# A change to a kernel

A Trainium2 kernel in raw Bass. Each change is traced through the code before it is run; then its result is given, and at the end why.

## The inputs

From the reference program:

~~~python
D_MODEL = 1024
BATCH = 1
SEQ = 128
DEPTH = 1
DEC_BATCH = 1
DEC_SEQ = 512
PAST_LEN = 128
GRID_W = 64
EPS = 1e-6
POOL_WIDTH = 256
POOL_GROUPS = 4
POOL_WINDOWS = (2, 4, 8, 16)
HYENA_WIDTH = 256
HYENA_BANDS = 16
HYENA_EMB = 1 + 2 * HYENA_BANDS
HYENA_FFN = 64
SCONV_WIDTH = 256
NA_HEADS = 8
NA_HEAD_DIM = 64
NA_WIDTH = NA_HEADS * NA_HEAD_DIM
NA_ROWS = 8
NA_COLS = 16
QBLK_COLS = 16
KBLK_COLS = 32
CTX_QBLK = 128
N_BRANCH = 4
IN_WIDTH = POOL_WIDTH + 3 * HYENA_WIDTH + 3 * SCONV_WIDTH + 3 * NA_WIDTH
MOE_GROUPS = 4
MOE_EXPERTS_PER_GROUP = 8
MOE_TOP_K = 2
MOE_D_FF = 256
kernel_name = 'hybrid_dit_step'
~~~

The reference program's inputs, by name, type and shape:

~~~text
x_prompt: float32 [1, 128, 1024]
x_sample: float32 [1, 512, 1024]
cache_k: float32 [1, 1, 128, 8, 64]
cache_v: float32 [1, 1, 128, 8, 64]
c: float32 [1, 1024]
c_ctx: float32 [1024]
w_ada: float32 [1, 1024, 6144]
b_ada: float32 [1, 6144]
norm_mix: float32 [1, 1024]
w_in: float32 [1, 1024, 3328]
w_gate: float32 [1, 1024, 4096]
b_gate: float32 [1, 4096]
pool_w: float32 [1, 4, 64, 64]
pool_scale: float32 [1, 256]
hyena_conv: float32 [1, 3, 768]
hyena_f1: float32 [1, 33, 64]
hyena_fb1: float32 [1, 64]
hyena_f2: float32 [1, 64, 64]
hyena_fb2: float32 [1, 64]
hyena_f3: float32 [1, 64, 256]
hyena_freq: float32 [1, 64]
hyena_decay: float32 [1, 256]
hyena_bias: float32 [1, 256]
sconv_w: float32 [1, 3, 256]
na_rpb: float32 [1, 8, 15, 31]
w_br_a: float32 [1, 256, 1024]
w_br_b: float32 [1, 256, 1024]
w_br_c: float32 [1, 256, 1024]
w_br_d: float32 [1, 512, 1024]
w_out: float32 [1, 1024, 1024]
norm_ffn: float32 [1, 1024]
w_route_group: float32 [1, 1024, 4]
b_route_group: float32 [1, 4]
w_route_exp: float32 [1, 4, 1024, 8]
b_route_exp: float32 [1, 4, 8]
w_e_gate: float32 [1, 4, 8, 1024, 256]
w_e_up: float32 [1, 4, 8, 1024, 256]
w_e_down: float32 [1, 4, 8, 256, 1024]
norm_final: float32 [1024]
~~~

## The kernel

This version passes the check below. Parts that the changes do not touch are left out, as marked.

~~~python
from contextlib import ExitStack
import numpy as np
import concourse.bass as bass
from concourse import mybir
F32 = mybir.dt.float32
U32 = mybir.dt.uint32
I32 = mybir.dt.int32
ALU = mybir.AluOpType
ACT = mybir.ActivationFunctionType
AX = mybir.AxisListType
P = 128
D = 1024
KD = D // P
TC, TL = 128, 512
T = TC + TL
NT = T // P
GRID_W = 64
HEADS, HD = 8, 64
NG, NE, FF = 4, 8, 256
EXPERTS = NG * NE
# ... lines 21 to 26 left out
WPAD = LPAD + TL + PAD
NBL, NBC = 3 * TL // 4, 3 * TC // 4
# ... lines 29 to 33 left out
BIAS0 = (256, 0, 0, 448)
TAB = 640
CHUNK = [[(64, 128, 1), (0, 64, 4)], [(0, 128, 1), (128, 128, 2)], [(0, 128, 2), (128, 128, 3)],
         [(0, 128, 3), (128, 64, 5)]]
CAP = 64
HD2 = D // 2
BLOCKS = -(-T // CAP)
# ... lines 41 to 61 stand in the diff
END = {pos: n for n, (at, b) in enumerate(BLOCK) for pos in at}
LATE = 4
W0 = 384
CW_ = 256
CHUNKS = [256, 512, 768, 1024, 1280, 1536, 0, 1792, 2048, 2304, 2560, 2816, 3072]
V_CHUNKS = (11, 12)
CHUNK_OF = {at // P + i: c for c, at in enumerate(CHUNKS) if c < 11 for i in range(2)}
# ... lines 69 to 72 left out
GPAIRS = list(range(2 * NT, len(BRANCHES) * KD, 2))
# ... lines 74 to 76 left out
    at, out = 0, {}
    for name, n in items:
        out[name] = (at, at + n)
        at += n
    out["_"] = (0, at)
    return out
# ... lines 83 to 89 stand in the diff
    f = np.float32
    blob = np.zeros((P, CB["_"][1]), f)
    def put(name, v):
        blob[:v.shape[0], CB[name][0]:CB[name][1]] = v
    i = np.arange(P)
    put("ident", np.eye(P))
    put("ones", np.ones((P, P)))
    put("before", i[:, None] < i[None, :])
    dist = np.concatenate([np.abs(np.arange(TC) - TC // 2) / (TC / 2), np.abs(np.arange(TL) - TL // 2) / (TL / 2)])
    put("negdist", -dist.reshape(NT, P).T)
    put("gid", np.tile(np.arange(NG) - 64.0, (P, 1)))
    put("eid", np.tile(np.arange(NE) - 64.0, (P, 1)))
    put("slot0", np.tile(np.arange(EXPERTS) * float(LIST), (P, 1)))
# ... lines 103 to 106 left out
    edge = np.ones((P, 2, 4, PAD))
    for s, L in enumerate((TC, TL)):
        for side in range(2):
            t = np.arange(PAD) + side * (L - PAD)
# ... lines 111 to 114 left out
    put("eps", np.full((P, 1), EPS))
    put("thr", np.tile(np.maximum(CAP * np.arange(BLOCKS), HALFCAP) * 1.0, (P, 1)))
    e, b = i[:32, None], np.arange(BLOCKS)[None, :]
    put("blk", np.stack([e + 0 * b, e * LIST + b * CAP], 2).reshape(32, -1))
    put("iota", np.tile(np.arange(NOV), (P, 1)))
    put("place", np.tile(np.arange(2 * CAP), (P, 1)))
# ... lines 121 to 130 stand in the diff
        a = 2 * np.pi * ((2 * np.arange(n // 2)[None, :] + 1) * np.arange(n)[:, None] % (2 * n)) / (2 * n)
        fwd = np.concatenate([np.cos(a[:L]), -np.sin(a[:L])], 1)
        b = a[L // 2:L // 2 + L].T * 1.0
        inv = np.concatenate([np.cos(b), -np.sin(b)], 0) * (2.0 / n)
        return fwd.astype(f), inv.astype(f)
    fl, il = odd_dft(TL)
# ... lines 137 to 142 left out
    def embed(L):
        t = np.arange(L, dtype=f)
# ... lines 145 to 150 left out
    def window(block, pieces):
        q = QC * block + i[:, None] % QC
        first = np.clip(q - 8, 0, GRID_W - 16)
        k = np.concatenate([np.tile(at + np.arange(n), GR) for at, n in pieces])[None, :]
        return np.where((k >= first) & (k < first + 16), 0.0, NEG)
# ... lines 156 to 158 left out
def make_steps():
# ... lines 160 to 167 left out
    for b in range(len(BRANCHES)):
        for dj in range(KD):
# ... lines 170 to 173 left out
            if n == 4 * NT:
                s += [("br",) + divmod(n - 1, KD)] + rows_turned
# ... lines 176 to 193 left out
            if not (att and paired):
                s += [("br", b, dj)]
            elif n > GPAIRS[0]:
                s += [("br",) + divmod(n - 1, KD)]
            if att:
                s += [("O", n)]
            n += 1
            if (b, dj) == (3, 5):
# ... lines 202 to 212 stand in the diff
STEPS = make_steps()
AT = {s: n for n, s in enumerate(STEPS)}
assert len(AT) == len(STEPS)
def loads_of(step):
    k = step[0]
    if k == "ada":
# ... lines 219 to 233 left out
    if k == "br":
# ... lines 235 to 238 left out
RING, HELD = 4, 2
SLOTF = 2048
# ... lines 241 to 244 left out
LOADS = list(LAST.items())
# ... lines 246 to 248 left out
for _name, _last in LOADS:
    _held = is_held(_name)
    _n = sum(is_held(x) == _held for x in PLACE)
    _slot = RING + _n % HELD if _held else _n % RING
# ... lines 253 to 258 left out
def build(nc, I, O):
    with ExitStack() as ctx:
        def sb(name, n, parts=P, dt=F32):
            return ctx.enter_context(nc.sbuf_tensor(name, [parts, n], dt))
        def sem(name):
            return ctx.enter_context(nc.semaphore(name))
# ... lines 265 to 274 left out
        RA = sb("hT_region", KD * T)
        RR = sb("ring_region", (RING + HELD) * SLOTF)
        RY = sb("mixer_region", 6 * T)
        RQ = sb("qkv_region", 12 * T)
        RP = sb("padded_region", 8 * WPAD)
        RD = sb("dft_region", 8 * NBL + 2 * NBC + 6 * TL + 2 * TC)
        RB = sb("bias_region", 1792)
        RH = sb("hyena_region", 8800)
        def c_(name, parts=P):
            return cb[0:parts, CB[name][0]:CB[name][1]]
        def v_(name):
            return colv[:, CV[name][0]:CV[name][1]]
        ident = c_("ident")
        hT = RA[:, :].rearrange("p (k t) -> p k t", k=KD)
        ring = [RR[:, SLOTF * s:SLOTF * (s + 1)] for s in range(RING + HELD)]
# ... lines 290 to 328 left out
        bias = [RB[:, TAB * h:TAB * (h + 1)] if h < 2 else RH[:, TAB * (h - 2):TAB * (h - 1)] for h in range(HEADS)]
        hb = 6 * TAB
        raw = [RQ[:, 256 * h:256 * (h + 1)] if h < 2 else RH[:, hb + 1536 + 256 * (h % 2):hb + 1792 + 256 * (h % 2)]
               for h in range(HEADS)]
        RW = [RQ[:, 512:512 + TAB], RH[:, hb + 2048:hb + 2048 + TAB]]
        ckr = RH[:, hb:hb + 512]
        cvr = RH[:, hb + 512:hb + 1024]
        ckT = RH[:, hb + 1024:hb + 1536].rearrange("p (j t) -> p j t", j=4)
        s_sb = RP[:, 0:2 * T].rearrange("p (i t) -> p i t", i=2)
        pT = RP[:, 2 * T:2 * T + 6 * P].rearrange("p (i k q) -> p i k q", i=2, k=3)
        vtile = [vrow[:, t, :] for t in range(4)] + [vrow[0:64, 4, :], RP[0:64, 2 * T + 6 * P:2 * T + 6 * P + HEADS * HD]]
        gate = RP[:, 4 * T:6 * T].rearrange("p (i t) -> p i t", i=2)
        gtmp = RP[:, 6 * T:7 * T]
        orow = RP[:, 7 * T:7 * T + P]
        krow = RP[:, 7 * T + P:7 * T + P + 512]
        rowb = RH[:, 0:8 * D].rearrange("p (i d) -> p i d", i=8)
        h2row = RY[:, 0:2 * D].rearrange("p (i d) -> p i d", i=2)
        junk = RY[:, 2 * D:3 * D]
# ... lines 347 to 349 left out
        wroute = RP[:, 0:KD * 36].rearrange("p (k n) -> p k n", k=KD)
        rbias = RP[:, 288:324]
        wscaled = RY[:, 3072:3648].rearrange("p (i k n) -> p i k n", i=2, k=KD)
        shifted = RY[:, 3648:3720].rearrange("p (i n) -> p i n", i=2)
        products = RY[:, 0:576].rearrange("p (i n k) -> p i n k", i=2, k=KD)
        shift_sums = RY[:, 576:648]
        lg = RP[:, 324:504].rearrange("p (t n) -> p t n", t=NT)
        b0 = 504
        def take(n):
            nonlocal b0
            b0 += n
            return RP[:, b0 - n:b0]
        m32 = take(160).rearrange("p (t g e) -> p t g e", t=NT, g=NG)
# ... lines 363 to 377 left out
        idx = [RB[:, EXPERTS * b:EXPERTS * (b + 1)] for b in range(2)]
        idxo = RB[:, 64:66]
        slotu = RB[:, 70:80]
        idsel = RB[:, 128:448].rearrange("p (n e) -> p n e", e=EXPERTS)
        ranked = RB[:, 448:608].rearrange("p (t e) -> p t e", e=EXPERTS)
        early = RB[0:EXPERTS, 1640:1640 + 2 * CAP]
        ssq_first, ssq_part = small[:, 55:60], small[:, 60:65]
        idxT = RB[0:EXPERTS, 1056:1568]
        idx_pair = RB[:, 608:608 + PAIRED // 2]
        perm = RB[0:EXPERTS, 736:768]
        keys = RB[0:EXPERTS, 768:800]
# ... lines 389 to 395 stand in the diff
        signed = take(2 * NT)
        ROWCOLS = 2 * EXPERTS + PAIRED // 2
        wsize, wprompt = take(ROWCOLS + 1), take(ROWCOLS + 1)
        wfurther = take(1)
        held = RR[:, RING * SLOTF:(RING + HELD) * SLOTF]
        quarter = KD // 2 * HALF
        T4s = [RQ[:, 1152:1152 + quarter], RP[:, 2560:2560 + quarter]]
        Tx = [[(held[:, quarter * i:quarter * (i + 1)] if i < 3 else T4s[late]).rearrange("p (k t) -> p k t", k=KD // 2)
               for i in range(4)] for late in range(2)]
        Sx = [[x[:, 512 * i:512 * (i + 1)].rearrange("p (k m) -> p k m", k=KD // 2) for i in range(3)]
              for x in (RQ[:, 2432:2432 + 1536], RP[:, 0:1536])]
        kept = [[x[:, HALF * i:HALF * (i + 1)] for i in range(2)] for x in (RQ[:, 3968:3968 + 640], RP[:, 3840:3840 + 640])]
        Tg = [[x.rearrange("p (k t) -> p k t", k=KD // 2) for x in
               (RB[:, 0:quarter], RH[:, 0:quarter], RH[:, hb + 1536:hb + 1536 + quarter],
                RH[:, hb + 1536 + quarter:hb + 1536 + 2 * quarter])],
              [x1[:, 0:5, :].rearrange("p t d -> p (t d)")[:, quarter * i:quarter * (i + 1)]
               .rearrange("p (k t) -> p k t", k=KD // 2) for i in range(4)]]
        Sg = [[x.rearrange("p (k m) -> p k m", k=KD // 2) for x in (RD[:, 5120:5632], RD[:, 5632:6144], last)]
              for last in (RY[:, 0:512], RP[:, 1760:2272])]
        kept_g = [[x[:, HALF * i:HALF * (i + 1)] for i in range(2)] for x in (RY[:, 512:1152], RP[:, 4480:5120])]
# ... lines 416 to 421 left out
        B11, B12, B21, B22 = [hT[:, KD // 2 * k:KD // 2 * (k + 1), HALF * h:HALF * (h + 1)] for k in range(2)
# ... lines 423 to 444 left out
        hid_d = nc.dram_tensor("h2_pairs", [NPAIR, D], F32, kind="Internal").ap()
        out_d = nc.dram_tensor("moe_pairs", [NPAIR, D], F32, kind="Internal").ap()
# ... lines 447 to 450 left out
        psum_full = [sem(f"psum_full{i}") for i in range(4)]
        psum_free = [sem(f"psum_free{i}") for i in range(4)]
        ring_full = [sem(f"ring_full{i}") for i in range(RING + HELD)]
        blob_in, vecs_in, x_in, filt_in, dft_in, cache_in, bias01_in, pw_in, route_in, nfin_in = (
            sem(n) for n in ("blob_in", "vecs_in", "x_in", "filt_in", "dft_in", "cache_in", "bias01_in",
                             "pw_in", "route_in", "nfin_in"))
        shift_ready, shift_done = sem("router_shift_products"), sem("router_shift_done")
        raw_out = [sem(f"mod_sums_out{h}") for h in range(2)]
        raw_in, brows_in, rows_made = sem("mod_sums_in"), sem("row_biases_in"), sem("mod_rows_made")
        rows_out, rows_in, list_init, list_out, places_done, perm_done = (
            sem(n) for n in ("rows_out", "rows_in", "list_init", "list_out", "places_done", "perm_done"))
        rpb_out, cond_in, ada_summed = sem("rpb_out"), sem("cond_in"), sem("modulation_summed")
        win_in, val_out, val_in = sem("window_in"), sem("values_out"), sem("values_in")
        h2_out = [sem(f"h2_out{i}") for i in range(2)]
        bias_in = [sem(f"bias_in{i}") for i in range(2)]
        x_again, kv_out, y_out = sem("x_again"), sem("kv_out"), sem("y_out")
        dve_own, act_own, pool_own = sem("dve_own"), sem("act_own"), sem("pool_own")
        (vec_done, scT_done, ssq_done, rms_done, xn_done, mod1_done, modulated, ident_in, rows_cleared, sin_in, sin_out, env_done, filt_done,
         abs_done, conv_done, u_done, hs_done, ysp_done, ya_pooled, yb_done, yc_done, padded_read, bias_ready01,
         bias_ready, exp_in, exp_out, merged_add, orow_done, mod_done, x1_done, ssq2_done, rms2_done,
         h2a_done, h2_done, gexp_in, gexp_out, mask_done, slots_done, flags_done, sel_done, list_ready) = (
            sem(n) for n in ("vec_done", "scT_done", "ssq_done", "rms_done", "xn_done", "mod1_done", "modulated", "ident_in", "rows_cleared", "sin_in",
# ... lines 473 to 476 left out
                             "mask_done", "slots_done", "flags_done", "sel_done", "list_ready"))
        def ps(step):
            return pair_ps[AT[step] % 4]
        def computed(eng, step):
            eng.wait_ge(psum_full[AT[step] % 4], AT[step] // 4 + 1)
        def drained(eng, step):
            eng.wait_ge(psum_free[AT[step] % 4], AT[step] // 4 + 1)
        def frees(ins, step):
            ins.then_inc(psum_free[AT[step] % 4], 1)
# ... lines 486 to 489 left out
        class Own:
            def __init__(self, eng, s):
                self.eng, self.s, self.n = eng, s, 0
            def put(self, ins):
                self.n += 1
                ins.then_inc(self.s, 1)
            def wait(self):
                self.eng.wait_ge(self.s, self.n)
# ... lines 498 to 507 stand in the diff
        BUFS = 4
        USES = [len(range(u, NBLK, BUFS)) for u in range(BUFS)]
        xg = [RY[:, HD2 * i:HD2 * (i + 1)] for i in range(BUFS)]
        sil, hid, hidT = ([RY[:, 2 * D + P * (2 * n + i):2 * D + P * (2 * n + i + 1)] for i in range(2)]
                          for n in range(3))
        xgT = [RP[:, 2 * D + HD2 * i:2 * D + HD2 * (i + 1)].rearrange("p (k h b) -> p k h b", k=4, h=2)
               for i in range(2)]
        yg = [RP[:, 3 * D + HD2 * i:3 * D + HD2 * (i + 1)] for i in range(BUFS)]
        w_full = [sem(f"expert_weights{i}") for i in range(SETS)]
        wd_full = [sem(f"expert_second_weights{i}") for i in range(SETS)]
        xg_full = [sem(f"gathered{i}") for i in range(BUFS)]
        y_sent = [sem(f"scattered{i}") for i in range(BUFS)]
        xT_full, xT_free, gu_full, gu_free, dn_full, dn_free, sil_done, ht_full, ht_free, ids_ready = (
            sem(n) for n in ("moe_x_turned", "moe_x_drained", "moe_up_full", "moe_up_free", "moe_down_full",
                             "moe_down_free", "moe_silu_done", "moe_hidden_turned", "moe_hidden_drained",
                             "expert_ids_ready"))
        scatters_done, pool_steps = sem("scatters_done"), sem("pool_steps")
        input_sums, weight_sums, product_kept = (
            sem(n) for n in ("input_sums", "weight_sums", "product_kept"))
        x_rest = sem("x_again_latent")
        g_input_sums, g_weight_sums, g_kept, gate_mixed, gate_ready = (
            sem(n) for n in ("gate_input_sums", "gate_weight_sums", "gate_product_kept", "gates_mixed", "gates_ready"))
        flags_counted, further_turned = sem("further_counted"), sem("further_listed")
        FC_PS, FL_PS = pair_ps[2][:, 2 * P:3 * P], pair_ps[2][:, HD2 + 2 * P:HD2 + 3 * P]
        ov_idx_in, ov_idx_ready = sem("further_idx_in"), sem("further_idx_ready")
        ov_w = sem("further_weights")
        MX, MG, MH, MD = ([pair_ps[n][:, HD2 * i:HD2 * (i + 1)] for i in range(2)] for n in range(4))
        fin_d = [RR[:, 2 * D * i:2 * D * (i + 1)].rearrange("p (s d) -> p s d", s=2) for i in range(NT)]
        fin_in = [sem(f"pair_rows_in{t}") for t in range(NT)]
# ... lines 537 to 542 stand in the diff
            return eng.value_load(ovi[0:1, 2 * NOV:2 * NOV + 1].bitcast(I32), min_val=0, max_val=NOV)
        @block.sync
        def _(sp):
            w_in, w_gate, w_out, w_ada = I["w_in"][0], I["w_gate"][0], I["w_out"][0], I["w_ada"][0]
            sp.dma_start(cb[:, 0:P], I["blob"][:, 0:P]).then_inc(ident_in, 16)
            sp.dma_start(cb[:, P:], I["blob"][:, P:]).then_inc(blob_in, 16)
            sp.dma_start(xrow[:, 0, :], I["x_prompt"][0]).then_inc(x_in, 16)
            sp.dma_start(xrow[:, 1:NT, :], I["x_sample"][0].rearrange("(t p) d -> p t d", p=P)).then_inc(x_in, 16)
            for name, _ in LOADS:
                at_slot, _, reader = PLACE[name]
                if reader:
                    computed(sp, reader)
                slot, landed = ring[at_slot], ring_full[at_slot]
                if name[0] in ("branch", "wout"):
                    src = w_out if name[0] == "wout" else [I["w_br_a"], I["w_br_c"], I["w_br_b"], I["w_br_d"]][name[1]][0]
                    at = 2 * P * name[-1]
                    sp.dma_start(slot.rearrange("p (k n) -> p k n", k=2),
                                 src[at:at + 2 * P, :].rearrange("(k p) n -> p k n", p=P)
                                 ).then_inc(landed, 16)
                else:
# ... lines 563 to 566 left out
                    else:
                        src, at = w_gate, D * BRANCHES[name[1]][1] + CW_ * name[2]
                    sp.dma_start(slot.rearrange("p (k n) -> p k n", k=KD),
                                 src[:, at:at + CW_].rearrange("(k p) n -> p k n", p=P)
                                 ).then_inc(landed, 16)
            computed(sp, ("gq", GPAIRS[-1]))
            sp.dma_start(x1[:, 0, :], I["x_prompt"][0]).then_inc(x_again, 16)
            sp.dma_start(x1[:, 1:NT, :], I["x_sample"][0].rearrange("(t p) d -> p t d", p=P)).then_inc(x_rest, 16)
# ... lines 575 to 577 left out
            def load_one(dst, src, e, done):
                sp.dma_start(dst, src[e] if isinstance(e, int) else
                             src[bass.ds(e, 1)].rearrange("a p k n -> (a p) k n")).then_inc(done, 16)
            def load_up(e, s, done):
                load_one(wsets[s][0][:, 0], wg, e, done)
                load_one(wsets[s][0][:, 1], wu, e, done)
            def load_down(e, s, done):
                for f in range(2):
                    src = wd[e][:, f, :] if isinstance(e, int) else wd[bass.ds(e, 1)].rearrange("a p k n -> (a p) k n")[:, f, :]
                    sp.dma_start(wsets[s][2][f], src).then_inc(done, 16)
# ... lines 588 to 604 stand in the diff
                sp.wait_ge(gu_full, END[pos - SETS] + 1)
                load_up(e, pos % SETS, w_full[pos % SETS])
                if pos > SETS:
                    sp.wait_ge(dn_full, END[pos - 1 - SETS] + 1)
                    load_down(before, (pos - 1) % SETS, wd_full[(pos - 1) % SETS])
                before = e
            sp.wait_ge(dn_full, END[EXPERTS - 1 - SETS] + 1)
            load_down(before, (EXPERTS - 1) % SETS, wd_full[(EXPERTS - 1) % SETS])
            n = n_further(sp)
            sp.wait_ge(dn_full, NBLK)
            with sp.If(n > 0):
                with sp.Fori(0, n) as i:
                    sp.wait_ge(dn_full, NBLK + i)
                    e = sp.value_load(ovi[0:1, bass.ds(i, 1)].bitcast(I32), min_val=0, max_val=EXPERTS - 1)
                    load_up(e, 0, ov_w)
                    load_down(e, 0, ov_w)
            sp.wait_ge(scatters_done, 1)
            for t in range(NT):
                for s in range(2):
                    sp.dma_start(fin_d[t][:, s, :], out_d[s * T + t * P:s * T + (t + 1) * P, :]
                                 ).then_inc(fin_in[t], 16)
            for t in range(NT):
                sp.wait_ge(fin_done, t + 1)
                dst = O[0][0] if t == 0 else O[1][0][(t - 1) * P:t * P, :]
                sp.dma_start(dst, x1[:, t, :]).then_inc(y_out, 16)
            sp.wait_ge(y_out, 16 * NT)
            sp.wait_ge(kv_out, 32)
        @block.gpsimd
        def _(pool):
            own = Own(pool, pool_own)
            own.put(pool.memset(vrows[0], 0.0))
            own.put(pool.memset(pwb[:], 0.0))
# ... lines 637 to 661 left out
            pool.dma_start(RD[:, :], I["dft"]).then_inc(dft_in, 16)
# ... lines 663 to 750 left out
            for b in range(1, 4):
# ... lines 752 to 754 left out
                for dj in range(KD):
                    drained(pool, ("br", b, dj))
# ... lines 757 to 803 left out
            with pool.If(n > 0):
                for i in range(2 * NT):
                    pool.indirect_dma_start(list_d, bass.IndirectOffsetOnAxis(ap=slotu[:, i:i + 1].bitcast(U32), axis=0),
                                            c_("pair")[:, i:i + 1], None).then_inc(list_out, 16)
# ... lines 808 to 811 left out
                with pool.Fori(0, n) as i:
                    at = pool.value_load(ovi[0:1, bass.ds(i + NOV, 1)].bitcast(I32), min_val=0,
                                         max_val=EXPERTS * LIST - CAP)
# ... lines 815 to 828 left out
        def _(act):
            own = Own(act, act_own)
            act.dma_start(vrows[1][0:8, :], I["c_ctx"].rearrange("(r c) -> r c", c=P)).then_inc(cond_in, 16)
            act.dma_start(vrows[1][8:16, :], I["c"][0].rearrange("(r c) -> r c", c=P)).then_inc(cond_in, 16)
            def squares():
# ... lines 834 to 838 left out
                own.wait()
                act.activation(rms, ssq, ACT.Sqrt, bias=c_("eps"), scale=1.0 / D).then_inc(rms_done, 1)
# ... lines 841 to 854 left out
            for st in STEPS:
                k = st[0]
                if k == "cond":
# ... lines 858 to 860 left out
                    own.wait()
# ... lines 862 to 939 left out
                elif k == "gate":
# ... lines 941 to 945 left out
                    if n >= 2:
                        drained(act, ("br", (n - 2) // KD, (n - 2) % KD))
# ... lines 948 to 977 left out
                elif k == "oa":
# ... lines 979 to 982 left out
                    own.link(act.activation(junk[:, 0:HD2], x1[:, t, 0:HD2], ACT.Square, accum_out=ssq_first[:, t:t + 1]))
                    own.put(act.activation(ssq_part[:, t:t + 1], ssq_first[:, t:t + 1], ACT.Identity, bias=c_("eps"),
                                           scale=1.0 / D))
                elif k == "ob":
                    t = st[1]
                    act.wait_ge(x1_done, 2 * t + 2)
                    own.link(act.activation(junk[:, HD2:D], x1[:, t, HD2:D], ACT.Square, accum_out=ssq[:, t:t + 1]))
                    act.activation(rms[:, t:t + 1], ssq[:, t:t + 1], ACT.Sqrt, bias=ssq_part[:, t:t + 1], scale=1.0 / D
                                   ).then_inc(ssq2_done, 1)
# ... lines 992 to 998 stand in the diff
                    act.activation(gx[1], gx[0], ACT.Exp)
                    act.activation(r5[4], r5[3], ACT.Exp).then_inc(gexp_out, 1)
            def turned(n, u):
                act.wait_ge(xT_full, n + 1)
                if not isinstance(n, int) or n >= 2:
                    act.wait_ge(gu_full, n - 1)
# ... lines 1005 to 1020 left out
            for t in range(NT):
                act.wait_ge(fin_sq, t + 1)
                own.link(act.activation(junk, x1[:, t, :], ACT.Square, accum_out=ssq[:, t:t + 1]))
                act.activation(rms[:, t:t + 1], ssq[:, t:t + 1], ACT.Sqrt, bias=c_("eps"), scale=1.0 / D
                               ).then_inc(fin_rms, 1)
        @block.vector
        def _(dve):
            own = Own(dve, dve_own)
            link, put = own.link, own.put
            ts, tt, stt = dve.tensor_scalar, dve.tensor_tensor, dve.scalar_tensor_tensor
            dve.memset(RB[:, 0:32 * KD], 0.0).then_inc(rows_cleared, 1)
            put(dve.memset(RP[:, :], 0.0))
            def normalise():
                dve.wait_ge(rms_done, 1)
                link(dve.reciprocal(rstd, rms))
                for t in range(NT):
                    ts(xrow[:, t, :], xrow[:, t, :], rstd[:, t:t + 1], None, ALU.mult).then_inc(xn_done, 1)
            def conv3(dst, src, w):
                n = WPAD - 2 * PAD
                link(ts(dst[:, PAD:PAD + n], src[:, PAD - 1:PAD - 1 + n], w[0], None, ALU.mult))
                link(stt(dst[:, PAD:PAD + n], src[:, PAD:PAD + n], w[1], dst[:, PAD:PAD + n], ALU.mult, ALU.add))
                return stt(dst[:, PAD:PAD + n], src[:, PAD + 1:PAD + 1 + n], w[2], dst[:, PAD:PAD + n], ALU.mult,
# ... lines 1043 to 1045 left out
            def sine_argument(n, st):
# ... lines 1047 to 1051 left out
                frees(ts(x, ps(st)[0:64, W0:1024], fb, fr, ALU.add, ALU.mult), st)
                drained(dve, st)
                magic = 1.5 * 2 ** 23
                link(ts(q, x, 1 / (2 * np.pi), magic, ALU.mult, ALU.add))
                link(ts(q, q, magic, None, ALU.subtract))
                c1 = 6.28125
                c2 = float(np.float32(np.round((2 * np.pi - c1) * 2 ** 21) / 2 ** 21))
# ... lines 1059 to 1062 left out
                ts(x, x, lim, -lim, ALU.min, ALU.max).then_inc(sin_in, 1)
# ... lines 1064 to 1085 left out
            def pool_mixer(j):
# ... lines 1087 to 1104 left out
                own.wait()
# ... lines 1106 to 1119 left out
            def spread(t, h, a, b):
# ... lines 1121 to 1124 left out
                own.wait()
                return tt(to, columns(a), columns(b), ALU.add)
            def combine(st):
# ... lines 1128 to 1131 left out
                if k == "p" and t in PAIRS:
                    if t == 14:
                        dve.wait_ge(bias_ready01, 2)
                    dve.wait_ge(product_kept, PAIRS.index(t) + 1)
# ... lines 1136 to 1149 left out
            def router_products():
# ... lines 1151 to 1156 left out
                own.wait()
                dve.tensor_reduce(shift_sums, products.rearrange("p i n k -> p (i n) k"), AX.X, ALU.add).then_inc(shift_ready, 1)
# ... lines 1159 to 1163 left out
            def route(t):
# ... lines 1165 to 1184 left out
                tt(m32[:, t], sel[:, 0, t], sel[:, 1, t], ALU.add).then_inc(mask_done, 1)
                dve.wait_ge(mask_done, t + 1)
# ... lines 1187 to 1191 left out
            def pair_weights():
# ... lines 1193 to 1210 left out
                own.wait()
                dve.sem_inc(weights_ready, 1)
            def lists(t):
# ... lines 1214 to 1224 left out
                own.wait()
# ... lines 1226 to 1245 left out
            def hyena_out(c):
# ... lines 1247 to 1254 left out
                own.wait()
# ... lines 1256 to 1329 left out
            def mix_gates(st):
# ... lines 1331 to 1335 left out
                if k == "gp":
                    dve.wait_ge(g_kept, GPAIRS.index(n) + 1)
# ... lines 1338 to 1342 left out
                elif k == "gn":
# ... lines 1344 to 1347 left out
                    own.wait()
                    frees(tt(s, left, s, ALU.add), st)
                else:
                    drained(dve, ("gn", n))
                    put(tt(two[:, 0:HALF], left, s, ALU.add))
                    own.wait()
# ... lines 1354 to 1356 left out
            def later_modulation():
# ... lines 1358 to 1361 left out
                stt(mrows[scale], mrows[scale], 1.0, nrows[scale], ALU.add, ALU.mult).then_inc(rows_made, 1)
            def sum_half(c, h):
# ... lines 1364 to 1369 left out
                for kt in range(KD):
                    for kind in range(2):
                        if kt == 0:
                            own.wait()
                            put(ts(sums[kind], w[:, 0, :], sc[:, kind, 0:1], None, ALU.mult))
                        else:
                            dve.wait_ge(dve_own, own.n - 1)
                            put(stt(sums[kind], w[:, kt, :], sc[:, kind, kt:kt + 1], sums[kind], ALU.mult, ALU.add))
                own.wait()
# ... lines 1379 to 1389 left out
            for st in STEPS:
# ... lines 1391 to 1393 left out
                elif k == "f3":
# ... lines 1395 to 1402 left out
                    stt(env[:, ts_:ts_ + n, :], f, -1.0, f, ALU.mult, ALU.max).then_inc(abs_done, 1)
# ... lines 1404 to 1491 left out
                elif k == "br":
# ... lines 1493 to 1502 left out
                elif k == "shift":
# ... lines 1504 to 1508 left out
                    own.wait()
# ... lines 1510 to 1529 left out
                elif k == "route":
                    route(st[1])
                elif k == "pos":
                    if st[1] == 0:
                        put(dve.memset(idxT[:, 2 * P:4 * P], 0.0))
                    lists(st[1])
                    if st[1] < NT - 1:
                        normal_rows(st[1] + 1)
                elif k == "early":
# ... lines 1539 to 1549 stand in the diff
                    link(dve.tensor_reduce(rank, keys, AX.X, ALU.add))
                    ts(perm, c_("ranks", 32), rank, None, ALU.is_equal).then_inc(perm_done, 1)
                elif k == "ids":
                    computed(dve, st)
                    frees(dve.tensor_copy(expert_ids.bitcast(I32), ps(st)[0:1, 0:EXPERTS]), st)
                    drained(dve, st)
                    dve.sem_inc(ids_ready, 1)
                elif k == "blocks":
                    computed(dve, st)
                    for b in range(2):
                        at = slice(CAP * b, CAP * (b + 1))
                        put(tt(idxT[:, P * b:P * (b + 1)].rearrange("e (h j) -> e h j", h=2),
                               *(x.unsqueeze(1).to_broadcast([EXPERTS, 2, CAP]) for x in
# ... lines 1563 to 1569 left out
                    own.wait()
                    frees(ins, st)
                elif k == "wlist":
# ... lines 1573 to 1575 left out
                    for b in range(2):
                        put(dve.tensor_copy(idxT[:, P * b:P * (b + 1)].rearrange("e (h j) -> e h j", h=2),
                                            ps(st)[0:EXPERTS, CAP * b:CAP * (b + 1)].unsqueeze(1)
                                            .to_broadcast([EXPERTS, 2, CAP])))
# ... lines 1580 to 1585 left out
                    own.wait()
                    frees(ins, st)
                elif k == "wperm":
                    computed(dve, st)
                    link(ts(wprompt[:, 0:ROWCOLS], ps(st)[:, 0:ROWCOLS], -1.0, None, ALU.mult))
                    link(tt(wsize[:, 0:ROWCOLS], ps(st)[:, 0:ROWCOLS], wprompt[:, 0:ROWCOLS], ALU.max))
                    ins = ts(wprompt[:, 0:ROWCOLS], ps(st)[:, 0:ROWCOLS], 0.0, None, ALU.is_lt)
                    own.wait()
                    frees(ins, st)
                elif k == "perm":
                    computed(dve, st)
                    put(ts(idx_pair.bitcast(U32), ps(st)[:, 2 * EXPERTS:2 * EXPERTS + PAIRED // 2], 2.0, c_("half"),
                           ALU.mult, ALU.add))
                    for b in range(2):
                        ins = ts(idx[b].bitcast(U32), ps(st)[:, EXPERTS * b:EXPERTS * (b + 1)], 2.0, c_("half"),
                                 ALU.mult, ALU.add)
                        if b == 0:
# ... lines 1603 to 1609 stand in the diff
            link(tt(opening, narrow, paired, ALU.add))
            dve.tensor_reduce(cnt[0:32, 0:1], fl5[0:32, 0:BLOCKS], AX.X, ALU.add).then_inc(flags_done, 1)
            dve.wait_ge(h2_done, NT)
            for h in range(2):
                at, half = slice(CAP * h, CAP * (h + 1)), slice(HD2 * h, HD2 * (h + 1))
                put(dve.tensor_copy(mod_latent[at], rowb[at, 1, half]))
                put(tt(mod_more[at], rowb[at, 0, half], rowb[at, 1, half], ALU.subtract))
            own.wait()
            def count_further():
                dve.wait_ge(flags_counted, 1)
                nb = BLOCKS
                link(stt(cnt[0:32, 1:2], FC_PS[0:32, 0:1], -2.0, opening, ALU.add, ALU.add))
                put(dve.tensor_copy(ovr[0:1, 2 * NOV:2 * NOV + 1], FC_PS[0:1, 8:9]))
                for b in range(nb):
                    link(ts(ovs[0:32, NOV * b:NOV * (b + 1)], c_("iota", 32), float(b), cnt[0:32, 1:2],
                            ALU.subtract, ALU.is_equal))
                    ts(ovs[0:32, NOV * b:NOV * (b + 1)], ovs[0:32, NOV * b:NOV * (b + 1)], fl5[0:32, b:b + 1],
                       None, ALU.mult).then_inc(sel_done, 1)
            def list_further():
                dve.wait_ge(further_turned, 1)
                link(dve.tensor_copy(ovr[0:1, 0:2 * NOV], FL_PS[0:1, 16:16 + 2 * NOV]))
                dve.tensor_copy(ovi[0:1, :].bitcast(I32), ovr[0:1, :]).then_inc(list_ready, 1)
            def pair_slots():
                for s, sel in enumerate((selA, selB)):
                    sel3 = sel.rearrange("p t g e -> p t (g e)")
                    link(tt(ranked, sel3, c_("slot0").unsqueeze(1).to_broadcast([P, NT, EXPERTS]), ALU.mult))
                    link(dve.tensor_reduce(slotf[:, NT * s:NT * (s + 1)], ranked, AX.X, ALU.add))
# ... lines 1637 to 1648 left out
            def result(n, b, u, sent, col):
                stt(mod_of[u], mod_more, wprompt[:, col:col + 1], mod_latent, ALU.mult, ALU.add).then_inc(mod_made, 1)
# ... lines 1651 to 1654 left out
                stt(yg[b], MD[u], wsize[:, col:col + 1], mod_of[u], ALU.mult, ALU.mult).then_inc(dn_free, 1)
            def result_of(n):
                at, b = BLOCK[n]
                col = 2 * EXPERTS + (at[0] - FIRST) // EVERY if len(at) == 2 else EXPERTS * b + at[0]
# ... lines 1659 to 1672 left out
            with dve.If(n > 0):
                with dve.Fori(0, n) as i:
# ... lines 1675 to 1679 left out
                    stt(wsize[:, ROWCOLS:ROWCOLS + 1], wfurther, -1.0, wfurther, ALU.mult, ALU.max).then_inc(further_weighed, 1)
                    ts(wprompt[:, ROWCOLS:ROWCOLS + 1], wfurther, 0.0, None, ALU.is_lt).then_inc(further_weighed, 1)
# ... lines 1682 to 1684 left out
            for n in range(NT + 1):
# ... lines 1686 to 1691 left out
                if n:
# ... lines 1693 to 1695 left out
                    stt(x1[:, t, :], x1[:, t, :], rstd[:, t:t + 1], fin_n, ALU.mult, ALU.mult).then_inc(fin_done, 1)
        @block.tensor
        def _(pe):
            mm = pe.matmul
# ... lines 1700 to 1708 left out
            def p_pair(k, t, w):
# ... lines 1710 to 1716 left out
                if k == "pm":
                    pe.wait_ge(weight_sums, PAIRS.index(t) + 1)
# ... lines 1719 to 1743 left out
            def attention_s(m):
# ... lines 1745 to 1747 left out
                keys = kT[a:a + HD, j, 0:TC] if t == 0 else ckT[a:a + HD, j, :]
# ... lines 1749 to 1753 left out
            for n, st in enumerate(STEPS):
# ... lines 1755 to 1892 left out
                elif k in ("gp", "gm", "gn", "gq"):
# ... lines 1894 to 1902 left out
                    elif k == "gm":
                        pe.wait_ge(g_weight_sums, GPAIRS.index(n_) + 1)
# ... lines 1905 to 1914 left out
                elif k == "gate":
# ... lines 1916 to 1918 left out
                    for kt in range(KD):
                        ins = wide(p_, w[:, kt, at:at + P], hT[:, kt, :], kt == 0, kt == KD - 1)
                elif k == "br":
# ... lines 1922 to 1932 left out
                    for i in range(kb):
# ... lines 1934 to 1939 left out
                        else:
                            mm(p_[:, W0:W0 + TC], w[:, i % 2, at], src[:, 0:TC], start=(i == 0), stop=(i == kb - 1))
                            ins = mm(p_[:, W0 + TC:1024], w[:, i % 2, at],
# ... lines 1943 to 1947 left out
                elif k == "shift":
                    pe.wait_ge(shift_ready, 1)
                    ins = mm(p_[:, 0:72], c_("ones"), shift_sums, start=True, stop=True)
# ... lines 1951 to 1959 left out
                    for i in range(4):
                        kt = 4 * half + i
                        ins = turn(p_[:, P * i:P * (i + 1)], x1[:, t, P * kt:P * (kt + 1)])
                elif k == "route":
                    t = st[1]
                    drained(pe, ("shift",))
# ... lines 1966 to 1973 stand in the diff
                    for i in range(2):
                        mm(p_[0:EXPERTS, 0:1], total[i], c_("ones")[:, 0:1], start=(i == 0), stop=(i == 1))
                    for i in range(2):
                        ins = mm(p_[0:EXPERTS, 32:64], c_("ones")[:, 0:EXPERTS], total[i], start=(i == 0), stop=(i == 1))
                elif k == "pos":
                    t = st[1]
                    pe.wait_ge(mask_done, t + 1)
                    ins = mm(p_[:, 0:EXPERTS], c_("before"), m32[:, t].rearrange("p g e -> p (g e)"), start=True,
                             stop=(t == 0))
                    if t:
                        ins = mm(p_[:, 0:EXPERTS], c_("ones"), cum[:, t], start=False, stop=True)
                elif k == "early":
                    pe.wait_ge(places_done, NT - 1)
                    for i, at in enumerate(NT * s + t for s in range(2) for t in range(NT - 1)):
                        ins = mm(p_[0:EXPERTS, 0:2 * CAP], idsel[:, at, :], atplace[:, at, :], start=(i == 0),
                                 stop=(i == 2 * NT - 3))
                elif k == "ids":
                    pe.wait_ge(perm_done, 1)
                    ins = mm(p_[0:1, 0:EXPERTS], c_("blk", 32).rearrange("p (b i) -> p b i", i=2)[:, 0, 0:1], perm,
                             start=True, stop=True)
                elif k == "blocks":
                    pe.wait_ge(places_done, NT)
                    drained(pe, ("early",))
                    for s in range(2):
                        ins = mm(p_[0:EXPERTS, 0:2 * CAP], idsel[:, NT * s + NT - 1, :], atplace[:, NT * s + NT - 1, :],
                                 start=(s == 0), stop=(s == 1))
                elif k == "wlist":
                    pe.wait_ge(weights_ready, 1)
                    for i in range(2 * NT):
                        ins = mm(p_[0:EXPERTS, 0:2 * CAP], idsel[:, i, :], atplace[:, i, :], start=(i == 0),
                                 stop=(i == 2 * NT - 1))
                elif k in ("perm", "wperm"):
                    drained(pe, ("blocks",) if k == "perm" else ("wlist",))
                    for b in range(2):
                        ins = mm(p_[:, EXPERTS * b:EXPERTS * (b + 1)],
                                 idxT[:, P * b:P * (b + 1)], perm,
                                 start=True, stop=True)
                    for b in range(2):
                        ins = mm(p_[:, 2 * EXPERTS:2 * EXPERTS + PAIRED // 2], idxT[:, P * (2 + b):P * (3 + b)],
                                 perm[:, FIRST + b:FIRST + b + EVERY * (PAIRED // 2 - 1) + 1:EVERY], start=(b == 0),
# ... lines 2014 to 2017 left out
            def count_further():
                pe.wait_ge(flags_done, 1)
                mm(FC_PS[0:32, 0:1], c_("before")[0:32, 0:32], cnt[0:32, 0:1], start=True, stop=True)
                mm(FC_PS[0:1, 8:9], cnt[0:32, 0:1], c_("ones")[0:32, 0:1], start=True, stop=True).then_inc(flags_counted, 1)
            def list_further():
                nb = BLOCKS
                pe.wait_ge(sel_done, nb)
                ids = c_("blk", 32).rearrange("p (b i) -> p b i", i=2)
                for i in range(2):
                    for b in range(nb):
                        ins = mm(FL_PS[0:1, 16 + NOV * i:16 + NOV * (i + 1)], ids[:, b, i:i + 1],
# ... lines 2029 to 2086 left out
            def up_of(n):
                at = BLOCK[n][0]
                if len(at) == 1:
                    pos = at[0]
                    up(n, n % 2, pos % SETS, w_full[pos % SETS], 32 * (pos // SETS + 1), n - 1)
                    return
                for pos in at:
                    pe.wait_ge(w_full[pos % SETS], 32 * (pos // SETS + 1))
                up_two(n, n % 2, [pos % SETS for pos in at])
            def down_of(n):
                at = BLOCK[n][0]
                if len(at) == 1:
                    pos = at[0]
                    down(n, n % 2, pos % SETS, wd_full[pos % SETS], 32 * (pos // SETS + 1), n - 1)
                    return
                for pos in at:
                    pe.wait_ge(wd_full[pos % SETS], 32 * (pos // SETS + 1))
# ... lines 2104 to 2149 left out
~~~

## The check

Each version is built for the chip and then run in the instruction-level simulator with its race detector on. The run must end, and the outputs must be finite and agree with the reference within bounds. A version can fail by a data race, a semaphore race, a deadlock, NaN or inf, wrong values, a read of memory that it has not written, or a refusal by the build. The simulator fills memory that was never written with NaN and refuses most reads of bytes that still belong to an earlier tile.

## Change 1, to the kernel above

~~~diff
--- before.py
+++ after.py
@@ -41,21 +41,22 @@
 LIST = BLOCKS * CAP
 NPAIR = 2 * T
 NOV = 20
-FIXED, WIDE, PAIRED = 2, 8, 12
+EARLY, WIDE, PAIRED = 4, 6, 12
 LONE = EXPERTS - PAIRED
+EARLY_FROM = 15
 HALFCAP = CAP // 2
-FIRST, EVERY = 1, 5
-_double, _single = list(range(WIDE)), list(range(WIDE, LONE))
-RANKS = []
+FIRST, EVERY = EARLY, 5
+_double, _single = list(range(EARLY, EARLY + WIDE)), list(range(EARLY + WIDE, LONE))
+RANKS = list(range(EARLY))
 for _i in range(PAIRED // 2):
-    RANKS += [_single.pop(0), LONE + 2 * _i, LONE + 2 * _i + 1]
-    RANKS += [(_double if _double and (_n == 0 or _i < 3) else _single).pop(0) for _n in range(2)]
-RANKS += _single
+    RANKS += [LONE + 2 * _i, LONE + 2 * _i + 1]
+    RANKS += [_double.pop(0) for _n in range(2) if _double]
+    RANKS += [_single.pop(0) for _n in range(3) if _single and len(RANKS) < FIRST + EVERY * (_i + 1)]
 assert sorted(RANKS) == list(range(EXPERTS))
 BLOCK = []
 for _pos, _rank in enumerate(RANKS):
     if _rank < LONE:
-        BLOCK += [((_pos,), b) for b in range(2 if _rank < WIDE else 1)]
+        BLOCK += [((_pos,), b) for b in range(2 if EARLY <= _rank < EARLY + WIDE else 1)]
     elif (_rank - LONE) % 2 == 0:
         BLOCK += [((_pos, _pos + 1), 0)]
 NBLK = len(BLOCK)
@@ -83,7 +84,7 @@
 CB = layout([("ident", P), ("ones", P), ("before", P), ("negdist", NT), ("gid", NG),
              ("eid", NE), ("slot0", EXPERTS), ("pair", 2 * NT), ("pairoff", 2 * NT), ("invwin", 2), ("edge", 2 * 4 * PAD),
              ("eps", 1), ("thr", BLOCKS), ("blk", 2 * BLOCKS), ("iota", NOV), ("half", 1), ("half_", 1), ("place", 2 * CAP), ("key", EXPERTS),
-             ("keycol", 1), ("ranks", EXPERTS), ("fold", 2)])
+             ("keycol", 1), ("ranks", EXPERTS), ("fold", 2), ("lead", EARLY)])
 CV = layout([("b_ada", 48), ("norm_mix", 8), ("b_gate", 32), ("norm_ffn", 8), ("pool_scale", 2),
              ("hyena_bias", 2), ("hyena_conv", 18), ("sconv_w", 6), ("fb1", 1), ("fb2", 1), ("freq", 1)])
 def constants():
@@ -121,10 +122,11 @@
     put("half_", i[:, None] // CAP)
     put("half", 4.0 * NPAIR + (i[:, None] // CAP))
     first = np.arange(EXPERTS)
-    key = (EXPERTS - 1.0 - first) + np.where(first < FIXED, 2.0 ** 20 * (FIXED - first), 0.0)
+    key = EXPERTS - 1.0 - first
     put("key", np.tile(key, (P, 1)))
     put("keycol", key[:, None])
     put("ranks", np.tile(np.array(RANKS, f), (P, 1)))
+    put("lead", np.tile(2.0 ** 20 * (EARLY - np.arange(EARLY)), (P, 1)))
     put("fold", (i[:, None] % 32 == np.arange(2)[None, :]) * 1.0)
     def odd_dft(L):
         n = 3 * L // 2
@@ -202,11 +204,15 @@
                 s += [("shift",)]
     for t in range(NT):
         s += [("oa", t)]
+        if t == 3:
+            s += [("leadids",)]
         if t:
             s += [("route", t - 1)]
         s += [("ob", t), ("ha", t)]
         if t:
             s += [("pos", t - 1)]
+        if t == 2:
+            s += [("lead",)]
         s += [("hb", t)]
     s += [("route", NT - 1), ("early",), ("count",), ("pos", NT - 1), ("ids",), ("blocks",), ("perm",), ("wlist",), ("wperm",)]
     return s
@@ -389,7 +395,15 @@
         kcol, rank, narrow, paired, opening = (RB[0:EXPERTS, 800 + i:801 + i] for i in range(5))
         expert_ids = RB[0:1, 832:864]
         cum = RB[:, 864:1056].rearrange("p (t e) -> p t e", e=EXPERTS)
-        atplace = RP[:, 3 * D:3 * D + 2 * NT * 2 * CAP].rearrange("p (n j) -> p n j", j=2 * CAP)
+        atplace = RP[:, 2944:2944 + 2 * NT * 2 * CAP].rearrange("p (n j) -> p n j", j=2 * CAP)
+        hturned = [RP[:, at:at + D].rearrange("p (k t) -> p k t", k=KD) for at in (1920, 4224)]
+        lead_ids = RB[0:1, 616:616 + EARLY]
+        leading = RB[0:EXPERTS, 624:624 + EARLY]
+        lead_rank, lead_col, lead_more, key_col = (RB[0:EXPERTS, 632 + i:633 + i] for i in range(4))
+        lead_keys, key_row = (RB[0:EXPERTS, 640 + 32 * i:672 + 32 * i] for i in range(2))
+        lead_diag = RB[0:EXPERTS, 1568:1600]
+        lead_weighed = RB[0:EXPERTS, 1600:1600 + EARLY]
+        early_narrow = RB[0:EXPERTS, 805:806]
         fin_n = RH[:, 2 * D:3 * D]
         mod_latent, mod_more = RH[:, 3 * D:3 * D + HD2], RH[:, 3 * D + HD2:4 * D]
         mod_of = [RH[:, HD2 * i:HD2 * (i + 1)] for i in range(2)]
@@ -498,10 +512,11 @@
             def link(self, ins):
                 self.put(ins)
                 self.wait()
-        wsets = [(RA[:, 0:4096], RD[:, 0:D], RD[:, D:2 * D]), (RD[:, 2048:6144], RQ[:, 0:D], RQ[:, D:2 * D]),
-                 (RH[:, 4096:8192], RA[:, 4096:5120], RY[:, 2816:3840]),
+        wsets = [(RR[:, 8192:12288], RQ[:, 0:D], RQ[:, D:2 * D]),
+                 (RA[:, 0:4096], RA[:, 4096:5120], RD[:, 5120:6144]),
                  (RR[:, 0:4096], RR[:, 4096:5120], RR[:, 5120:6144]),
-                 (RR[:, 6144:10240], RR[:, 10240:11264], RR[:, 11264:12288])]
+                 (RD[:, 0:4096], RR[:, 6144:7168], RR[:, 7168:8192]),
+                 (RH[:, 4096:8192], RD[:, 4096:5120], RY[:, 2816:3840])]
         wsets = [(ab.rearrange("p (g h x) -> p g h x", g=2, h=2),
                   ab.rearrange("p (g k f) -> p k g f", g=2, k=KD), c) for ab, *c in wsets]
         SETS = len(wsets)
@@ -537,6 +552,7 @@
         fin_sum, fin_sq, fin_rms, fin_done = (sem(f"final_{n}") for n in ("sum", "x2", "rms", "done"))
         weights_ready, mod_made, further_weighed = (
             sem(n) for n in ("pair_weights_ready", "row_modulation", "further_weights_ready"))
+        lead_chosen, lead_ready = sem("early_experts_chosen"), sem("early_expert_ids_ready")
         block = ctx.enter_context(nc.Block())
         def n_further(eng):
             eng.wait_ge(list_ready, 1)
@@ -588,17 +604,22 @@
             def load_expert(e, s):
                 load_up(e, s, w_full[s])
                 load_down(e, s, wd_full[s])
+            def early_expert(pos):
+                return sp.value_load(lead_ids[0:1, pos:pos + 1].bitcast(I32), min_val=0, max_val=EXPERTS - 1)
+            def expert_at(pos):
+                return sp.value_load(expert_ids[0:1, pos:pos + 1].bitcast(I32), min_val=0, max_val=EXPERTS - 1)
+            sp.wait_ge(lead_ready, 1)
+            computed(sp, ("br", 3, KD - 1))
+            for pos in range(2):
+                load_expert(early_expert(pos), pos)
             computed(sp, ("ob", NT - 1))
-            for e in range(FIXED):
-                load_expert(e, RANKS.index(e))
+            for pos in range(2, EARLY):
+                load_expert(early_expert(pos), pos)
             computed(sp, ("route", NT - 1))
             sp.wait_ge(h2_done, NT)
-            def expert_at(pos):
-                return sp.value_load(expert_ids[0:1, pos:pos + 1].bitcast(I32), min_val=0, max_val=EXPERTS - 1)
             sp.wait_ge(ids_ready, 1)
-            for pos in range(SETS):
-                if RANKS[pos] >= FIXED:
-                    load_expert(expert_at(pos), pos)
+            for pos in range(EARLY, SETS):
+                load_expert(expert_at(pos), pos)
             before = None
             for pos in range(SETS, EXPERTS):
                 e = expert_at(pos)
@@ -992,7 +1013,9 @@
                 elif k in ("ha", "hb"):
                     t, k0 = st[1], 4 * int(k == "hb")
                     computed(act, st)
-                    frees(act.activation(hT[:, k0:k0 + 4, P * t:P * (t + 1)],
+                    if t >= 2 and k0 == 0:
+                        computed(act, ("route", t - 2))
+                    frees(act.activation(hturned[t % 2][:, k0:k0 + 4, :],
                                          ps(st)[:, 0:HD2].rearrange("p (k t) -> p k t", k=4), ACT.Copy), st)
                 elif k == "perm":
                     act.wait_ge(gexp_in, 1)
@@ -1539,11 +1562,30 @@
                     computed(dve, st)
                     frees(dve.tensor_copy(early, ps(st)[0:EXPERTS, 0:2 * CAP]), st)
                     drained(dve, st)
+                elif k == "lead":
+                    computed(dve, st)
+                    put(stt(lead_col, ps(st)[0:32, 0:1], float(EXPERTS), c_("keycol", 32), ALU.mult, ALU.add))
+                    frees(stt(lead_keys, ps(st)[0:32, 32:64], float(EXPERTS), c_("key", 32), ALU.mult, ALU.add), st)
+                    drained(dve, st)
+                    own.wait()
+                    link(ts(lead_keys, lead_keys, lead_col, None, ALU.is_gt))
+                    link(dve.tensor_reduce(lead_rank, lead_keys, AX.X, ALU.add))
+                    link(ts(leading, c_("iota", 32)[:, 0:EARLY], float(EARLY_FROM), lead_rank, ALU.add, ALU.is_equal))
+                    link(tt(lead_weighed, leading, c_("lead", 32), ALU.mult))
+                    link(dve.tensor_reduce(lead_more, lead_weighed, AX.X, ALU.add))
+                    put(tt(key_col, c_("keycol", 32), lead_more, ALU.add))
+                    ts(lead_diag, c_("ident", 32)[:, 0:EXPERTS], lead_more, None, ALU.mult).then_inc(lead_chosen, 1)
+                elif k == "leadids":
+                    computed(dve, st)
+                    dve.tensor_copy(lead_ids.bitcast(I32), ps(st)[0:1, 0:EARLY]).then_inc(lead_ready, 1)
+                    frees(tt(key_row, ps(st)[0:32, 32:64], c_("key", 32), ALU.add), st)
+                    drained(dve, st)
+                    own.wait()
                 elif k == "count":
                     computed(dve, st)
                     nb = BLOCKS
-                    put(stt(kcol, ps(st)[0:32, 0:1], float(EXPERTS), c_("keycol", 32), ALU.mult, ALU.add))
-                    put(stt(keys, ps(st)[0:32, 32:64], float(EXPERTS), c_("key", 32), ALU.mult, ALU.add))
+                    put(stt(kcol, ps(st)[0:32, 0:1], float(EXPERTS), key_col, ALU.mult, ALU.add))
+                    put(stt(keys, ps(st)[0:32, 32:64], float(EXPERTS), key_row, ALU.mult, ALU.add))
                     frees(tt(fl5[0:32, 0:nb], ps(st)[0:32, 0:1].to_broadcast([32, nb]), c_("thr", 32), ALU.is_gt), st)
                     own.wait()
                     link(ts(keys, keys, kcol, None, ALU.is_gt))
@@ -1603,7 +1645,9 @@
                             put(ins)
                     own.wait()
                     frees(ins, st)
-            put(ts(narrow, rank, WIDE - 0.5, None, ALU.is_gt))
+            put(ts(early_narrow, rank, EARLY - 0.5, None, ALU.is_lt))
+            link(ts(narrow, rank, EARLY + WIDE - 0.5, None, ALU.is_gt))
+            put(tt(narrow, narrow, early_narrow, ALU.add))
             link(ts(paired, rank, LONE - 0.5, None, ALU.is_gt))
             put(tt(fl5[0:32, 0:1], fl5[0:32, 0:1], paired, ALU.mult))
             put(tt(fl5[0:32, 1:2], fl5[0:32, 1:2], narrow, ALU.mult))
@@ -1966,8 +2010,20 @@
                     for kt in range(KD):
                         if kt % 4 == 0:
                             drained(pe, ("hb" if kt else "ha", t))
-                        ins = mm(p_[:, 0:36], hT[:, kt, P * t:P * (t + 1)], wscaled[:, min(t, 1), kt, :], start=(kt == 0),
+                        ins = mm(p_[:, 0:36], hturned[t % 2][:, kt, :], wscaled[:, min(t, 1), kt, :], start=(kt == 0),
                                  stop=(kt == KD - 1))
+                elif k == "lead":
+                    pe.wait_ge(mask_done, 2)
+                    total = (cum[:, 1], m32[:, 1].rearrange("p g e -> p (g e)"))
+                    for i in range(2):
+                        mm(p_[0:EXPERTS, 0:1], total[i], c_("ones")[:, 0:1], start=(i == 0), stop=(i == 1))
+                    for i in range(2):
+                        ins = mm(p_[0:EXPERTS, 32:64], c_("ones")[:, 0:EXPERTS], total[i], start=(i == 0), stop=(i == 1))
+                elif k == "leadids":
+                    pe.wait_ge(lead_chosen, 1)
+                    mm(p_[0:1, 0:EARLY], c_("blk", 32).rearrange("p (b i) -> p b i", i=2)[:, 0, 0:1], leading,
+                       start=True, stop=True)
+                    ins = mm(p_[0:EXPERTS, 32:64], c_("ones")[0:EXPERTS, 0:EXPERTS], lead_diag, start=True, stop=True)
                 elif k == "count":
                     pe.wait_ge(mask_done, NT)
                     total = (cum[:, NT - 1], m32[:, NT - 1].rearrange("p g e -> p (g e)"))
~~~

### Trace

1. The diff, in order.
 - Constants: `EARLY, WIDE, PAIRED = 4, 6, 12` (was 2, 8, 12). `FIRST` goes from 1 to 4 with `EVERY` still 5; `RANKS` and `BLOCK` are built anew.
 - `layout` and blob: new `lead` entry, `key` loses its bonus.
 - `make_steps`: `("leadids",)` at t=3, `("lead",)` at t=2.
 - Buffers: `atplace` to RP 2944, `hturned` at RP 1920 and 4224, small tiles in RB 616 to 704, 1568 to 1604 and 805.
 - `wsets`: five sets, re-laid over RR, RQ, RA, RD, RH, RY.
 - Semaphores `lead_chosen`, `lead_ready`.
 - SP: early expert loads by value, after `lead_ready`.
 - ACT: `ha`/`hb` write `hturned`, with a wait on `("route", t - 2)`.
 - DVE: steps `lead`, `leadids`; `count` uses `key_col`, `key_row`; `narrow` gains `early_narrow`.
 - PE: `route` reads `hturned`; steps `lead`, `leadids`.

2. `RANKS`, by hand. `LONE` = 32 - 12 = 20, `_double` = 4..9, `_single` = 10..19, and `RANKS` starts as [0,1,2,3].
 - i=0: 20, 21 go to positions 4, 5. Doubles 4, 5 go to 6, 7, so the length is 8. The next line is `[_single.pop(0) for _n in range(3) if _single and len(RANKS) < FIRST + EVERY * (_i + 1)]`. The list is complete before `+=` extends `RANKS`, so `len(RANKS)` stays 8 in all three trips; 8 < 9 holds three times. Singles 10, 11, 12 go to 8, 9, 10, and the length is 11, not 9.
 - i=1: 22, 23 go to 11, 12; doubles 6, 7 to 13, 14; 15 < 14 is false.
 - i=2: 24, 25 go to 15, 16; doubles 8, 9 to 17, 18; 19 < 19 is false.
 - i=3: 26, 27 go to 19, 20; three singles 13, 14, 15 bring the length to 24.
 - i=4: 28, 29 at 24, 25, then 16, 17, 18; length 29. i=5: 30, 31 at 29, 30, then 19; length 32.
 The assertion on `sorted(RANKS)` holds, since it counts ranks and not places.

3. Do pairs have to start at `FIRST + EVERY * i`? They start at 4, 11, 15, 19, 24, 29. The PE step `perm`/`wperm` takes `perm[:, FIRST + b:FIRST + b + EVERY * (PAIRED // 2 - 1) + 1:EVERY]`, which for b=0 is columns 4, 9, 14, 19, 24, 29 and for b=1 is 5, 10, 15, 20, 25, 30. DVE defines `perm` by `ts(perm, c_("ranks", 32), rank, None, ALU.is_equal)`, so column 9 is the expert at position 9, rank 11. The second column of `idx_pair` therefore lists experts at positions 9 and 10, and the third those at 14 and 15.

4. Does the use side compensate? `result_of` computes `(at[0] - FIRST) // EVERY`: (11-4)//5 = 1 and (15-4)//5 = 2. These select exactly the mislisted columns. The old construction gave pairs at 1, 6, 11, 16, 21, 26, matching `FIRST` = 1 and `EVERY` = 5. Meanwhile `up_of` waits for the weights of positions 11 and 12 on `w_full[pos % SETS]`. So block (11, 12) applies the weights of ranks 22 and 23 to tokens of ranks 11 and 12, and block (15, 16) applies ranks 24 and 25 to tokens of ranks 7 and 22. The use of `idx_pair` in the gather and scatter is left out, but the column for the row weights is printed, and it is formed by the same slice.

5. What remains of the displaced experts? Ranks 23, 24, 25 appear in no column of the pair list (22 appears only as the second half of column 2). Their blocks are not in `idx` columns used singly, because `BLOCK` lists them only as pairs. The further list takes block 0 of a paired rank only through `fl5[0:32, 0:1]` times `paired`, that is when its count exceeds `HALFCAP` = 32. With 1280 pairs over 32 experts the mean is 40, and these are low ranks, so counts at or below 32 are expected there. Their rows of `out_d` then get no scatter. SP loads every row with `sp.dma_start(fin_d[t][:, s, :], out_d[...])`. `out_d` is an internal DRAM tensor, and no printed line fills it beforehand. Unwritten rows hold NaN in the simulator, and this load reads them.

6. Can the block order hang? `END` comes from `BLOCK`, and SP, PE and DVE all walk the same positions. SP's wait for position 11 is `END[6] + 1`, an earlier block. Both loads of pair (11, 12) wait for blocks before it. No cycle shows.

7. `hturned` overlap: [1920, 2944), `atplace` 10 × 128 = 1280 words to 4224, then [4224, 5248). They abut without overlap. Reuse at t=2 for `ha` waits on `route` 0 by `computed(act, ("route", t - 2))`; `hb` follows on the same queue. Closed for the printed owners.

8. `lead`: PE waits `mask_done` 2; `cum[:, 1]` is the same operand that `pos` 1 takes behind `mask_done` 2, issued just before. `leading` and `lead_diag` reach PE through `lead_chosen`, and links precede the increment. `key_col` and `key_row` are waited by `own.wait()` in `leadids` or by its preceding semaphores: `key_col` is a `put`, and that wait comes before `count`; `key_row` is freed through `frees` and then `drained(dve, st)`. Closed, and the Trainium skill's Vector engine page, which says same-engine read-after-write needs a semaphore, is satisfied.

9. RB tiles: `idx_pair` is 608 to 614, `lead_ids` 616 to 620, `lead_keys` and `key_row` 640 to 704, `perm` from 736. `lead_diag` starts at 1568 where `idxT` ends. No overlap among these names.

10. Early loads: `lead_ready` is raised at t=3, after every `br`, gate and `gq` step in PE's order. RA is no longer written by `ha`, so set 1 over RA follows the last gate read. The readers of RR 8192 to 12288 by late held loads are partly left out; nothing printed conflicts.

11. `narrow`: the sum with `early_narrow` is put before `link(paired)`, whose wait covers it. Closed.

12. Weighing: the misplacement of pairs in step 2 is fixed at build time and met on every schedule. Twice-scattered rows of positions 9, 10 and 14 could show as an ordering fault, but the scatter lines are left out. Wrong finite rows are certain, yet rows never written should turn up as NaN first. The forecast is NaN, with plain wrong values as the next candidate.

Verdict before the run: it produces NaN or inf (chance of passing: 5 in 100).

### Result

The version failed with a data race.

~~~text
RaceCondition: Single-core race (core 0)
WRITE(moe_pairs) without proper synchronization with prior op WRITE(moe_pairs) that updates scattered2 to 48, but this WRITE only waited on scattered2 >= 32. Both are SDMA packets (numbered per (queue, engine) ring, over the whole run, in the order their producers registered them): prior is packet #163 on SWDGE queue 0 (qPoolDynamic) engine 0; current is packet #167 on SWDGE queue 0 (qPoolDynamic) engine 0: same ring (engine 0), but no packet from #163 up to (not including) #167 carries DMB or WB, and a bit on the later packet itself orders nothing before it. Remedy: DMB or WB on the earlier p [cut]
Prior Instruction I-1372 :  PL DMACopy out=[dt.float32@moe_pairs_set:[[512, 2560], [1, 512]]] in=[dt.float32@padded_region_set+4096:[[5312, 128], [1, 512]], dt.uint32@bias_region_set+9:[[1792, 128], [1, 1]], R[Pool_val_2559_1370]] queue=qPoolDynamic mode=Copy oob_is_err=False cce_op=AluOpType.bypass single_packet=False ant_dge_precooked=False  update:S[scattered2]+=16
Current Instruction I-1388 :  PL DMACopy out=[dt.float32@moe_pairs_set:[[512, 2560], [1, 512]]] in=[dt.float32@padded_region_set+3072:[[5312, 128], [1, 512]], dt.uint32@bias_region_set+609:[[1792, 128], [1, 1]], R[Pool_val_2559_1386]] queue=qPoolDynamic mode=Copy oob_is_err=False cce_op=AluOpType.bypass single_packet=False ant_dge_precooked=False  update:S[scattered0]+=16
~~~

## Trying a fix

Steps 2 to 4 found it. `bias_region_set+9` is `idx[0]` column 9, block 10 (`scattered2`); `+609` is `idx_pair` column 1, block 12 (`scattered0`). Both scatter position 9's rows. The message's remedy is cut. A repair must fix the length before popping, so pairs start every `EVERY` positions.

~~~diff
--- before.py
+++ after.py
@@ -52,5 +52,5 @@
     RANKS += [LONE + 2 * _i, LONE + 2 * _i + 1]
     RANKS += [_double.pop(0) for _n in range(2) if _double]
-    RANKS += [_single.pop(0) for _n in range(3) if _single and len(RANKS) < FIRST + EVERY * (_i + 1)]
+    RANKS += [_single.pop(0) for _n in range(FIRST + EVERY * (_i + 1) - len(RANKS)) if _single]
 assert sorted(RANKS) == list(range(EXPERTS))
 BLOCK = []
~~~

The range is now evaluated once, giving 1, 1, 1, 3, 3 and at most 3 singles; the last turn finds one left. Pairs start at 4, 9, 14, 19, 24, 29, as the slice and `result_of` assume, so the rows of blocks 10 and 12 are disjoint. `NBLK` stays 32 and every load wait names an earlier block. The run stopped before the later blocks and the further loop on set 0, so a fault in those or in the values may remain; a pass is likely. Chance of passing: 82 in 100.

The patched version passed the check.

The pass confirms pairs at 4, 9, 14, 19, 24, 29, each filling the slice columns; the patched version was not run on a chip. This cures the fault: it adds no wait and gives up nothing of the change, since the five sets, early loads and single blocks of the early experts stay. No other printed place needs mending. The run does not show how many further blocks the inputs needed, so that loop may be untested.

## Why change 1 failed

A pair column and a single column may be scattered with nothing to order them only if no row of `moe_pairs` stands in both. Before the change the placement of the pairs guaranteed this: each position belonged to one kind of block, so the rows were disjoint. No semaphore wait ordered the rows of block 12 after those of block 10, because the `y_sent` waits made for the reuse of a buffer reach back four blocks, not two.

The rule is in the message and in the Trainium skill's DMA page: a later write is not ordered after an earlier one merely because both are on the same ring. A wait on the earlier DMA's full completion count orders them; the message also names a barrier bit (DMB or WB) on the earlier packet, which these packets did not carry. A chip would be harmed too: either write may land last, and block 12 applies the wrong weights in any order, so a wait alone would not have been a repair.

The trace in hindsight. Steps 2 to 4 reached the cause; step 12 chose the wrong outcome. It set aside "Twice-scattered rows of positions 9, 10 and 14 could show as an ordering fault" and ranked NaN first. The printed code gives the order: SP reads `out_d` only after `sp.wait_ge(scatters_done, 1)`. The line that raises it is left out, but by its name it follows the scatters, so the doubled writes are met before any unwritten row.

Steps 4 and 5 also miscount. Position 15 holds rank 24, so block (15, 16) takes the tokens of ranks 7 and 24, not "7 and 22". The ranks in no pair column are 22, 23 and 25, not "23, 24, 25", and 22 is not in column 2 either. No run reached step 5's NaN. The patched version has neither the misplaced weights nor the missing rows, since its pairs stand on the slice.

To carry over. When a list built in steps must match a strided slice, compute the position of each group and compare it with the slice's columns. If two scatters then write the same rows, ask which is met first: their missing order or a later read of rows left unwritten.
